# A change to a kernel

A Trainium2 kernel in Tile. Each change is traced through the code before it is run; then its result is given, and at the end why.

## The inputs

From the reference program:

~~~python
D_MODEL = 2048
BATCH = 1
SEQ = 256
DEPTH = 2
PLE_DIM = 256
D_FF = 4 * D_MODEL
EPS = 1e-6
NEG = -1e30
FORCE_BONUS = 1e6
LRU_WIDTH = D_MODEL // 2
LRU_HEADS = 16
LRU_HEAD_DIM = LRU_WIDTH // LRU_HEADS
CONV_WIDTH = 4
LRU_C = 8.0
POOL_WIDTH = D_MODEL // 2
POOL_WINDOWS = (2, 4, 8, 16)
POOL_GROUPS = len(POOL_WINDOWS)
POOL_GROUP_DIM = POOL_WIDTH // POOL_GROUPS
AB_IN = 2 * LRU_WIDTH + POOL_WIDTH
AB_MIX = LRU_WIDTH + POOL_WIDTH
N_HEADS = 16
HEAD_DIM = D_MODEL // N_HEADS
N_KV = 4
HPG = N_HEADS // N_KV
KV_WIDTH = N_KV * HEAD_DIM
CMP_LEN = 32
CMP_STRIDE = 16
CMP_HIDDEN = 512
SEL_LEN = 64
SEL_TOPN = 16
WINDOW = 512
N_BRANCH = 3
Q_BLOCK = 32
C_MIX = N_HEADS * HEAD_DIM
C_IN = C_MIX + 6 * KV_WIDTH + N_BRANCH * N_HEADS
N_EVEN = (DEPTH + 1) // 2
N_ODD = DEPTH // 2
HEAD_DIM_2 = 128
N_HEADS_2 = D_MODEL // HEAD_DIM_2
A_Q_HEADS = N_HEADS_2 // 2
A_KV_HEADS = A_Q_HEADS // 4
A_HALF_WINDOW = 128
B_HEADS = N_HEADS_2 - A_Q_HEADS
C_HEADS = N_HEADS_2
GRID_W = 64
def setup_inputs(seed=0):
    out = dict(first_inputs(seed))
    for name, value in second_inputs(seed + 1).items():
        if name != "x":
            out[name + "_2"] = value
    return out
def setup_inputs(seed=0):
    import zlib
    import numpy as np
    out = dict(_drawn_inputs(seed))
    spreads = {}
    factors = {'ab_conv_b': 3.252,
     'ab_b_rgate': 8.0,
     'ab_b_igate': 6.57,
     'c_cmp_pos_k': 8.0,
     'c_cmp_pos_v': 8.0,
     'ln_ple_g': 7.008,
     'ln_ab_2': 7.061,
     'sink_a_2': 8.0,
     'ln_c_2': 8.0,
     'rpb_c_2': 6.201,
     'ln_f_2': 2.854}
    for name, (base, spread) in spreads.items():
        noise = np.random.default_rng([zlib.crc32(name.encode()), seed]).standard_normal(out[name].shape)
        drawn = base * np.exp(spread * noise) if base else spread * noise
        out[name] = __import__('jax').numpy.asarray(drawn.astype(out[name].dtype))
    for name, factor in factors.items():
        out[name] = (out[name] * factor).astype(out[name].dtype)
    return out
~~~

## The kernel

This version passes the check below. Parts that the changes do not touch are left out, as marked.

~~~python
import numpy as np
import concourse.bass as bass
import concourse.tile as tile
from concourse import mybir
F32 = mybir.dt.float32
F32R = mybir.dt.float32r
AF = mybir.ActivationFunctionType
ALU = mybir.AluOpType
AX = mybir.AxisListType
D = 2048
T = 256
KC = D // 128
NEG = -1e30
LOOK = 4
# ... lines 15 to 20 stand in the diff
def unit_order(ns, nk, dn, dk, ks=None):
    first = ns[:dn]
    ks = list(range(nk)) if ks is None else ks
    out = [(k, n) for n in first for k in ks[:nk - dk]]
    out += [(k, n) for n in first for k in ks[nk - dk:]]
# ... lines 26 to 58 left out
class Gemm:
    def __init__(self, w, order, rhs, evac):
        self.w, self.rhs, self.evac = w, rhs, evac
        self.units = order
        self.last = {n: i for i, (k, n) in enumerate(order)}
        self.first = {}
        for i, (k, n) in enumerate(order):
            self.first.setdefault(n, i)
        self.ps = {}
        self.ready = lambda n: True
        assert len(order) % 16 == 0
        self.slabs = [(self, i) for i in range(len(order) // 16)]
class Builder:
    def __init__(self, tc, a, out, stop=None):
# ... lines 73 to 78 stand in the diff
    def act(self, out, in_, func=AF.Copy, **kw):
        self.nc.scalar.activation(out, in_, func, **kw)
    def tt(self, out, a, b, op):
        self.nc.vector.tensor_tensor(out, a, b, op)
    def stt(self, out, a, s, b, op0, op1):
        self.nc.vector.scalar_tensor_tensor(out, a, s, b, op0, op1)
    def ts(self, out, a, s1, s2=None, op0=ALU.mult, op1=None):
        if op1 is None:
            self.nc.vector.tensor_scalar(out, a, s1, None, op0)
        else:
# ... lines 89 to 95 stand in the diff
        t = self.scr.tile([128, T], F32, name="ev_t", tag="ev_t", bufs=3)
        self.tt(t, ps[:, T:2 * T], l, ALU.add)
        return t
    def spawn(self, gen):
        t = [gen, None]
        self.tasks.append(t)
        self.step(t)
    def tick(self):
        for t in list(self.tasks):
            self.step(t)
        while self.evacs and self.evacs[0][0].ready(self.evacs[0][1]):
# ... lines 107 to 131 stand in the diff
        self.slabs = stream
        self.raw = {}
# ... lines 134 to 137 left out
    def load(self, upto):
        while self.n_dma < min(upto, 2 * len(self.slabs)):
            g, i = self.slabs[self.n_dma // 2]
            q = self.n_dma % 2
            r = self.rawp.tile([128, 1024], F32, name="raw", tag="raw", bufs=NRAW)
            self.nc.sync.dma_start(r, g.w[2 * i + q])
            self.raw[self.n_dma] = r
            self.n_dma += 1
    def do_split(self, upto):
        while self.n_split < min(upto, 2 * len(self.slabs)):
            j = self.n_split
            self.load(j + NRAW)
# ... lines 150 to 159 stand in the diff
        for s in range(self.pos, self.pos + nslab):
            g, i = self.slabs[s]
# ... lines 162 to 173 stand in the diff
                        ui = i * 16 + h * 8 + u
                        k, n = g.units[ui]
                        if ui == g.first[n]:
# ... lines 177 to 180 left out
                        c = slice(u * 128, (u + 1) * 128)
                        st, la = ui == g.first[n], ui == g.last[n]
# ... lines 183 to 185 left out
                        else:
                            self.mm(ps, hi[:, c], x, start=st, stop=False)
                            self.mm(ps[:, T:2 * T], lo[:, c], x[:, 0:T], start=False, stop=False)
                        if la:
                            self.evacs.append((g, n))
                else:
                    g.emit(i, h, hi, lo)
        self.pos += nslab
    def norm_begin(self, gcol, dst, eps):
        s = self.scr.tile([128, T], F32, name="sumsq", tag="sumsq", bufs=2)
        return dict(g=gcol, dst=dst, eps=eps, sum=s, done=0, rstd=None)
    def sq_add(self, acc, x, first):
# ... lines 198 to 211 stand in the diff
            self.spawn(self.norm_end(st))
    def stat(self, acc, out):
        for t in range(2):
            self.mm(out[:, t:t + 1], acc[:, t * 128:(t + 1) * 128], self.ones[:, 0:1])
    def rsqrt(self, v):
        y = self.scr.tile([128, 2], F32, name="rs_y", tag="rs_y", bufs=2)
        u = self.scr.tile([128, 2], F32, name="rs_u", tag="rs_u", bufs=2)
        self.nc.gpsimd.tensor_tensor(y, v, self.mhalf, ALU.pow)
        for _ in range(2):
# ... lines 221 to 223 left out
            self.tt(y, y, u, ALU.mult)
        return y
    def spread(self, y):
        dg = self.scr.tile([128, T], F32, name="dg", tag="dg", bufs=1)
        for t in range(2):
            self.ts(dg[:, t * 128:(t + 1) * 128], self.ident, y[:, t:t + 1])
        yield
        yield
# ... lines 232 to 237 stand in the diff
    def norm_end(self, st):
        yield
# ... lines 240 to 245 stand in the diff
        st["rstd"] = yield from self.spread(y)
    def residual(self, n, ps, nxt):
        t = self.comb(ps)
        self.tt(self.h[:, n, :], self.h[:, n, :], t, ALU.add)
        if nxt is not None:
            self.norm_chunk(nxt, n)
    def tok_major(self, v, dst):
        yield
# ... lines 254 to 259 stand in the diff
        self.act(u, x, AF.Square)
        self.stt(u, u, 1.0 / GELU_C, x, ALU.add, ALU.mult)
        self.act(u, u, AF.Tanh, scale=GELU_S * GELU_C)
        return u
    def l0_setup(self, p):
# ... lines 265 to 267 left out
        nc.scalar.dma_start(self.icnt, a["pool_icnt"])
        self.a_all = p.tile([128, 4, T], F32, name="a_all", tag="a_all", bufs=1)
        self.v_all = p.tile([128, 4, T], F32, name="v_all", tag="v_all", bufs=1)
        self.i_all = p.tile([128, 4, T], F32, name="i_all", tag="i_all", bufs=1)
        self.hl = [None] * 8
        self.out_n = 0
        self.us = {}
        lam = self.vec("lam")
        def sm(name):
            return p.tile([128, 8], F32, name=name)
        ab, e, s, s2, acc = sm("sp_ab"), sm("sp_e"), sm("sp_s"), sm("sp_s2"), sm("sp_acc")
        self.act(ab, lam, AF.Abs)
        self.act(e, ab, AF.Exp, scale=-1.0)
        self.ts(s, e, 2.0, op0=ALU.add)
        nc.vector.reciprocal(s, s)
        self.tt(s, s, e, ALU.mult)
        self.tt(s2, s, s, ALU.mult)
# ... lines 285 to 292 left out
        self.ts(self.nsp, acc, -4.0)
        self.ts(self.psp, acc, 4.0)
        self.hbr, self.hbi = sm("hbr"), sm("hbi")
        self.ts(self.hbr, self.vec("b_r"), 0.5)
        self.ts(self.hbi, self.vec("b_i"), 0.5)
    def l0_evac(self, n, ps):
        rstd = self.norm["rstd"]
        t = self.comb(ps)
        p = self.p0
        if n < 8:
            xc = p.tile([128, 3 + T], F32, name="xc", tag="xc", bufs=2)
            self.nc.vector.memset(xc[:, 0:3], 0.0)
            self.tt(xc[:, 3:], t, rstd, ALU.mult)
            self.spawn(self.lru(n, xc))
        elif n >= 16:
            u = p.tile([128, 16 + T], F32, name="u", tag="u", bufs=3)
            self.nc.vector.memset(u[:, 0:16], 0.0)
            self.tt(u[:, 16:], t, rstd, ALU.mult)
            c = n - 16
            self.us[c] = u
            if c % 2:
                self.spawn(self.pool_group(c // 2, self.us.pop(c - 1), self.us.pop(c)))
        else:
            g = p.tile([128, T], F32, name="gt", tag="gt", bufs=2)
            self.tt(g, t, rstd, ALU.mult)
            self.spawn(self.lru_out(n - 8, g))
    def lru(self, c, xc):
        p = self.p0
        cv = p.tile([128, T], F32, name="cv", tag="cv", bufs=2)
        gw = p.tile([128, 2, 128], F32, name="gw", tag="gw", bufs=2)
# ... lines 323 to 335 stand in the diff
        self.act(th, ps[:, 0:T], AF.Tanh, scale=0.5, bias=self.hbr[:, s])
        self.act(ti, ps[:, T:2 * T], AF.Tanh, scale=0.5, bias=self.hbi[:, s])
# ... lines 338 to 346 stand in the diff
            self.act(self.v_all, self.v_all, AF.Sqrt, scale=0.25)
            yield
            for i in range(4):
                b = self.v_all[:, i, :]
                self.tt(b, b, self.i_all[:, i, :], ALU.mult)
                hl = self.i_all[:, i, :]
                self.nc.vector.tensor_tensor_scan(hl, self.a_all[:, i, :], b, 0.0, ALU.mult, ALU.add)
                self.hl[c - 3 + i] = hl
                yield
    def lru_out(self, c, g):
        yield (lambda: self.hl[c] is not None)
        th = self.gelu_parts(g, T, self.p0)
        yield
        self.stt(g, th, 1.0, g, ALU.add, ALU.mult)
# ... lines 361 to 366 stand in the diff
        self.nc.sync.dma_start(pw, self.a["pool_w"][g])
        ds = []
        for u in (u0, u1):
            cur, lo = u, 0
            for lev in range(g + 1):
                sh = 1 << lev
                lo += sh
                nx = p.tile([128, 16 + T], F32, name="pl", tag="pl", bufs=2)
                self.tt(nx[:, lo:], cur[:, lo:], cur[:, lo - sh:16 + T - sh], ALU.add)
                cur = nx
            d = p.tile([128, T], F32, name="pd", tag="pd", bufs=2)
            self.tt(d[:, 0:16], cur[:, 16:32], self.icnt[:, g, :], ALU.mult)
            self.tt(d[:, 0:16], d[:, 0:16], u[:, 16:32], ALU.subtract)
# ... lines 380 to 397 stand in the diff
        self.cmpT = [p.tile([128, 4, T], F32, name="kcT"), p.tile([128, 4, T], F32, name="vcT")]
        self.kcmp = self.vcmp = self.gates = None
        self.done1 = self.sc1 = 0
# ... lines 401 to 407 stand in the diff
    def l1_evac(self, n, ps):
        rstd = self.norm["rstd"]
        t = self.comb(ps)
        p = self.p1
        if n < 16:
            q = p.tile([128, T], F32, name="q", tag="q", bufs=4)
            self.stt(q, t, HD_SCALE, rstd, ALU.mult, ALU.mult)
            self.spawn(self.nsa_head(n, q))
# ... lines 416 to 427 left out
        else:
            gt = p.tile([128, T], F32, name="glt", tag="kvv", bufs=2)
# ... lines 430 to 437 left out
    def l1_v(self, g, w, d, v):
        yield from self.tok_major(d, v)
        self.kv[g, w] = v
    def l1_gates(self, gt):
        self.act(gt, gt, AF.Tanh, scale=0.5)
        self.ts(gt, gt, 0.5, 0.5, ALU.mult, ALU.add)
        yield
# ... lines 445 to 454 stand in the diff
            self.b, self.w, self.which = b, w, which
            self.slabs = [(self, i) for i in range(8)]
            self.ps = None
            self.st = {}
        def prep(self, i, h):
            b, p = self.b, self.b.p1
            l = i * 4 + h * 2
            src = b.cmpT[self.which]
            blk = p.tile([128, 2, 60], F32, name="blk", tag="blk", bufs=2)
            st = p.tile([128, 2, 128], F32R, name="bst", tag="bst", bufs=3)
            b.nc.vector.memset(st[:, :, 120:128].bitcast(F32), 0.0)
            for r in range(2):
                v = src[:, :, l + r:l + r + 225:16]
                b.ts(blk[:, r, :].rearrange("p (g n) -> p g n", g=4), v,
                     b.pos_kv[:, self.which, l + r:l + r + 1], op0=ALU.add)
            b.act(st[:, :, 0:60], blk)
            b.tt(st[:, :, 60:120], blk, st[:, :, 0:60].bitcast(F32), ALU.subtract)
            self.st[i, h] = st
        def emit(self, i, h, hi, lo):
            b = self.b
            st = self.st.pop((i, h))
            for q in range(2):
# ... lines 477 to 480 left out
                c = slice(q * 512, (q + 1) * 512)
                b.mm(self.ps, st[:, q, :], hi[:, c], start=l == 0, stop=False)
                b.mm(self.ps, st[:, q, :], lo[:, c], start=False, stop=l == 31)
            if i == 7 and h == 1:
# ... lines 485 to 491 stand in the diff
            b.act(cs, self.ps)
            b.n_open -= 1
            yield
# ... lines 495 to 500 stand in the diff
            yield
            b.stt(x, th, 1.0, x, ALU.add, ALU.mult)
            b.ts(x, x, 0.5)
            yield
            ps = b.psum.tile([128, 512], F32, name="sc", tag="sc", bufs=2)
# ... lines 506 to 511 stand in the diff
            else:
                for g in range(4):
# ... lines 514 to 519 stand in the diff
    def nsa_head(self, h, q):
        p, g, nc = self.p1, h // 4, self.nc
        yield (lambda: self.kcmp is not None and self.vcmp is not None and self.gates is not None
               and all((g, w) in self.kv for w in range(4)) and self.sc1 == h and self.done1 >= h - 2)
        bias = p.tile([128, 414], F32, name="biash", tag="biash", bufs=2)
        nc.sync.dma_start(bias, self.a["nsa_bias"][h])
        P = p.tile([128, 2, 384], F32, name="P1", tag="P1", bufs=2)
# ... lines 527 to 532 stand in the diff
            self.mm(sc[:, 0:128], q[:, 0:128], k[:, 0:128])
            self.mm(sc[:, 128:384], q[:, 128:256], k)
# ... lines 535 to 573 stand in the diff
            nc.tensor.transpose(ps[:, 0:128], P[:, br, 0:128], self.ident)
# ... lines 575 to 583 stand in the diff
        self.mm(o, self.vcmp[:, g, :], pct, start=True, stop=False)
        for br in range(2):
# ... lines 586 to 595 stand in the diff
        p, nc = self.p2, self.nc
        yield (lambda: vready() and self.started2 == h)
        self.started2 += 1
        bias = p.tile([128, 512], F32, name="bias2", tag="bias2", bufs=2)
        nc.sync.dma_start(bias, bias_src)
        v = v()
# ... lines 602 to 621 stand in the diff
        nc.vector.reciprocal(den, den)
        for t in range(2):
            c = slice(t * T, (t + 1) * T)
            self.ts(P[:, c], P[:, c], den[:, t:t + 1])
        yield
        ps = self.psum.tile([128, 512], F32, name="pt", tag="pt", bufs=2)
        for t in range(2):
# ... lines 629 to 640 stand in the diff
        self.done2 += 1
    def v2_make(self, key, d):
        v = self.p2.tile([128, 2, 128], F32, name="v2", tag="v2", bufs=3)
        yield from self.tok_major(d, v)
        self.vs2[key] = v
    def z_out(self, h, z):
        th = self.p2.tile([128, T], F32, name="zth", tag="zth", bufs=3)
        self.act(th, z, AF.Tanh, scale=0.5)
        yield (lambda: h in self.o2)
        self.stt(z, th, 1.0, z, ALU.add, ALU.mult)
# ... lines 651 to 656 stand in the diff
        if scale is None:
            self.tt(d, t, self.norm["rstd"], ALU.mult)
        else:
            self.stt(d, t, scale, self.norm["rstd"], ALU.mult, ALU.mult)
        return d
    def ab2_evac(self, n, ps):
        if n < 8 or 12 <= n < 20:
            q = self.put2(n, ps, "q2", 3, HD_SCALE)
            if n < 8:
# ... lines 666 to 672 stand in the diff
            self.ks2[("a", n - 8) if n < 10 else ("b", n - 20)] = self.put2(n, ps, "k2", 3)
        elif n < 12 or n < 36:
            d = self.put2(n, ps, "v2t", 2)
            self.spawn(self.v2_make(("a", n - 10) if n < 12 else ("b", n - 28), d))
        else:
            z = self.put2(n, ps, "z2", 5)
            self.spawn(self.z_out(n - 36, z))
# ... lines 680 to 694 left out
        def f(n, ps):
            t = self.comb(ps)
            self.tt(t, t, self.norm["rstd"], ALU.mult)
            self.stt(t, t, 0.0, t, ALU.max, ALU.mult)
            self.split(hid[n], t)
        return f
    def vec(self, name):
        o, n = VEC[name]
        return self.vecs[:, o:o + n]
    def phase(self, tasks_name, nslab):
        self.run(nslab)
    def build(self):
        from contextlib import ExitStack
        tc, nc, a = self.tc, self.nc, self.a
        with ExitStack() as ctx:
            const = ctx.enter_context(tc.tile_pool(name="const", bufs=1))
            self.scr = ctx.enter_context(tc.tile_pool(name="scr", bufs=2))
            self.rawp = ctx.enter_context(tc.tile_pool(name="rawp", bufs=NRAW))
# ... lines 713 to 715 left out
            bufA = [const.tile([128, 512], F32R, name=f"A{k}") for k in range(KC)]
            bufB = [const.tile([128, 512], F32R, name=f"B{k}") for k in range(KC)]
            self.ident = const.tile([128, 128], F32, name="ident")
            self.ones = const.tile([128, 128], F32, name="ones")
            self.mhalf = const.tile([128, 2], F32, name="mhalf")
            self.vecs = const.tile([128, VEC_N], F32, name="vecs")
# ... lines 722 to 724 left out
            gl0 = gemm("w_l0_in", "l0_in", bufA, self.l0_evac)
# ... lines 726 to 735 left out
            gt0 = gemm("w_gate0", "ffn", bufA, None)
            gl1 = gemm("w_l1_in", "l1_in", bufB, self.l1_evac)
            cmpk, cmpv = Builder.Compress(self, a["w_cmp"][0], 0), Builder.Compress(self, a["w_cmp"][1], 1)
            gl1o = gemm("w_l1_out", "out", bufA, None)
            f1 = ffn(1, bufB, bufA)
            pj1 = Gemm(a["w_proj1"], ORDERS["proj"], lambda k: self.px[k], None)
            gt1 = gemm("w_gate1", "ffn", bufB, None)
            gab = gemm("w_ab2_in", "ab2_in", bufA, self.ab2_evac)
            gabo = gemm("w_ab2_out", "out", bufB, None)
            gc = gemm("w_c2_in", "c2_in", bufA, self.c2_evac)
            gco = gemm("w_c2_out", "out", bufB, None)
            l1 = gl1.slabs[:4]
            cs = cmpk.slabs + cmpv.slabs
            for i, s in enumerate(gl1.slabs[4:]):
                l1.append(s)
                if i < len(cs):
                    l1.append(cs[i])
            stream = gl0.slabs + gl0o.slabs
            for g in f0:
                stream = stream + g.slabs
            stream = stream + pj0.slabs + gt0.slabs + l1 + gl1o.slabs
            for g in f1:
                stream = stream + g.slabs
            stream = stream + pj1.slabs + gt1.slabs + gab.slabs + gabo.slabs + gc.slabs + gco.slabs
            self.stream_init(stream)
            nc.scalar.dma_start(self.vecs, a["vecs"])
            for i in range(4):
                eng = nc.scalar if i % 2 == 0 else nc.gpsimd
                eng.dma_start(self.h[:, i * 4:(i + 1) * 4, :], a["xT"][:, i * 4:(i + 1) * 4, :])
            self.load(NRAW)
            nc.gpsimd.dma_start(self.ident, a["ident"])
            nc.vector.memset(self.ones, 1.0)
            nc.vector.memset(self.mhalf, -0.5)
            def load_p(i, p):
                self.px = [p.tile([128, 512], F32R, name=f"px{k}") for k in range(2)]
                t = p.tile([128, 2, T], F32, name="pT")
                nc.sync.dma_start(t, a["pT"][i])
                for k in range(2):
                    self.split(self.px[k], t[:, k, :])
            def set_ready(g, st, more=None):
                g.ready = lambda n: st["rstd"] is not None and (more is None or more(n))
            def mlp(i, X, st, nxt_g, nxt_eps, gs, p):
                self.norm = st
                hid = bufB if X is bufA else bufA
# ... lines 780 to 795 left out
            def ple(i, st, pj, gt, done, p, last):
# ... lines 797 to 806 left out
                def ge2(n, t):
                    yield
                    self.stt(t, t, 1.0, proj[:, n, :], ALU.add, ALU.mult)
                    hn = self.h[:, n, :]
                    self.stt(hn, t, 0.5, hn, ALU.mult, ALU.add)
                    done(n)
                pj.evac = pe
                gt.evac = ge
# ... lines 815 to 824 stand in the diff
            self.norm = st
            set_ready(gl0, st)
            self.y = bufB
            with tc.tile_pool(name="l0", bufs=1) as p:
                self.l0_setup(p)
                self.run(24)
                nst = self.norm_begin(self.vec("g_mlp0"), bufA, 1e-6)
                gl0o.evac = lambda n, ps: self.residual(n, ps, nst)
                self.run(3)
                assert not [t for t in self.tasks]
            self.run(13)
            with tc.tile_pool(name="ple0", bufs=1) as p:
                nst = mlp(0, bufA, nst, "g_ple0", 1e-6, f0, p)
                n1 = self.norm_begin(self.vec("g_mix1"), bufB, 1e-6)
                ple(0, nst, pj0, gt0, lambda n: self.norm_chunk(n1, n), p, lambda: n1["done"] == KC)
# ... lines 840 to 842 left out
            with tc.tile_pool(name="l1", bufs=1) as p:
# ... lines 844 to 853 left out
            s1 = self.scr.tile([128, T], F32, name="sumsq", tag="sumsq", bufs=2)
            na = self.norm_begin(self.vec("g_ab2"), bufA, 1e-5)
            cnt = [0]
            fin = {}
# ... lines 858 to 867 stand in the diff
                    self.spawn(double_norm())
            def double_norm():
                yield
                yield
# ... lines 872 to 877 stand in the diff
                self.ts(m2, ps[:, 2:4], 1.0 / D)
                y1 = self.rsqrt(v)
                v2 = self.scr.tile([128, 2], F32, name="rs_v", tag="rs_v", bufs=2)
                self.tt(m2, m2, y1, ALU.mult)
                self.tt(m2, m2, y1, ALU.mult)
                self.ts(v2, m2, 1e-5, op0=ALU.add)
                y2 = self.rsqrt(v2)
                self.tt(y2, y2, y1, ALU.mult)
# ... lines 886 to 896 left out
            with tc.tile_pool(name="b2", bufs=1) as p:
# ... lines 898 to 911 left out
                def last(n, ps):
                    self.residual(n, ps, None)
                    hn = self.h[:, n, :]
                    self.sq_add(s, hn, c2[0] == 0)
                    c2[0] += 1
                    self.act(hn, hn, AF.Copy, scale=self.vec("g_f2")[:, n:n + 1])
# ... lines 918 to 920 left out
            ps = self.psum.tile([128, 512], F32, name="sc", tag="sc", bufs=2)
# ... lines 922 to 932 left out
            for i in range(4):
                for k in range(4 * i, 4 * i + 4):
                    eng = nc.gpsimd if k % 4 == 3 else nc.vector
                    eng.tensor_tensor(self.h[:, k, :], self.h[:, k, :], r, ALU.mult)
                nc.sync.dma_start(self.out[:, 4 * i:4 * i + 4, :], self.h[:, 4 * i:4 * i + 4, :])
    def drain_tasks(self):
# ... lines 939 to 944 stand in the diff
VEC_N = 0
for _n, _c in ([(f"g_{x}", 16) for x in ("mix0", "mix1", "mlp0", "mlp1", "ple0", "ple1", "fin", "ab2", "c2", "f2")]
               + [("lam", 8), ("b_r", 8), ("b_i", 8), ("cb", 8), ("cw0", 8), ("cw1", 8), ("cw2", 8), ("cw3", 8),
                  ("pscale", 8), ("sink", 8)]):
# ... lines 949 to 963 left out
def _consts():
# ... lines 965 to 971 left out
    dc = t[:, None] - (np.arange(15)[None, :] * 16 + 31)
    neg = f(NEG)
    mult = (np.abs(rel) <= 64).astype(int) + (rel % 4 == 0) + (rel % 16 == 0)
    for h in range(16):
        b = np.where(rel >= 0, -slopes[h] * rel.astype(f), neg).astype(f)
        bc = np.where(dc >= 0, -slopes[h] * dc.astype(f), neg).astype(f)
        nsa.append(np.concatenate([b[:128, :128], b[128:, :], bc[:128], bc[128:]], axis=1))
        bb = -slopes[h] * np.abs(rel).astype(f)
        if h < 8:
            bb = np.where(np.abs(rel) <= 128, bb, neg)
# ... lines 982 to 988 stand in the diff
    icnt = np.stack([f(1) / np.minimum(t[:16] + 1, w).astype(f) for w in (2, 4, 8, 16)])
    return dict(
        ident=np.eye(128, dtype=f), nsa_bias=np.stack(nsa), ab_bias=np.stack(ab),
        cmp_valid=np.ascontiguousarray(val), st2=st2,
        pool_icnt=np.ascontiguousarray(np.broadcast_to(icnt[None], (128, 4, 16))),
    )
def _layout(i):
# ... lines 996 to 1018 left out
    gw = np.zeros((128, 16, 128), f)
# ... lines 1020 to 1032 left out
    vec = np.zeros((128, VEC_N), f)
# ... lines 1034 to 1040 left out
    dc = np.clip(c[None, :] - c[:, None] + 15, 0, 30)
    c0 = np.clip(c - 8, 0, 48)
# ... lines 1043 to 1059 left out
~~~

## The check

Each version is built for the chip and then run in the instruction-level simulator with its race detector on. The run must end, and the outputs must be finite and agree with the reference within bounds. A version can fail by a data race, a semaphore race, a deadlock, NaN or inf, wrong values, a read of memory that it has not written, or a refusal by the build. The simulator fills memory that was never written with NaN and refuses most reads of bytes that still belong to an earlier tile. Tile gives a tile its slot at its first write; tiles of one tag take their slots in the order in which the code first writes them, while other ready work may be reordered; a deadlock over slots is found when the kernel is built.

## Change 1, to the kernel above

~~~diff
--- before.py
+++ after.py
@@ -15,6 +15,7 @@
 NRAW = 6
 NSPLIT = 5
 NMM = 3
+LATE = "late"
 GELU_C = 0.044715
 GELU_S = 0.7978845608028654
 HD_SCALE = 128 ** -0.5
@@ -73,6 +74,7 @@
         self.tc, self.nc, self.a, self.out, self.stop = tc, tc.nc, a, out, stop
         self.tasks = []
         self.evacs = []
+        self.lates = []
         self.n_open = 0
     def mm(self, out, lhsT, rhs, start=True, stop=True):
         self.nc.tensor.matmul(out, lhsT, rhs, start=start, stop=stop)
@@ -89,7 +91,7 @@
             self.nc.vector.tensor_scalar(out, a, s1, s2, op0, op1)
     def split(self, dst, src):
         self.act(dst[:, 0:T], src)
-        self.tt(dst[:, T:2 * T], src, dst[:, 0:T].bitcast(F32), ALU.subtract)
+        self.lates.append(lambda: self.tt(dst[:, T:2 * T], src, dst[:, 0:T].bitcast(F32), ALU.subtract))
     def comb(self, ps):
         l = self.scr.tile([128, T], F32, name="ev_l", tag="ev_l", bufs=2)
         self.act(l, ps[:, 0:T])
@@ -107,25 +109,36 @@
             g, n = self.evacs.pop(0)
             g.evac(n, g.ps.pop(n))
             self.n_open -= 1
-    def step(self, t):
-        if t[1] is None or t[1]():
+    def late(self):
+        while self.lates:
+            f = self.lates.pop(0)
+            if callable(f):
+                f()
+            else:
+                self.step(f, True)
+    def step(self, t, again=False):
+        if again or t[1] is None or (t[1] is not LATE and t[1]()):
             try:
                 t[1] = next(t[0])
+                if t[1] is LATE:
+                    self.lates.append(t)
             except StopIteration:
                 self.tasks.remove(t)
     def room(self):
         n = 0
         while self.n_open >= NMM:
             self.tick()
+            self.late()
             n += 1
             assert n < 100
         self.n_open += 1
     def busy(self):
-        return bool(self.evacs or self.tasks)
+        return bool(self.evacs or self.tasks or self.lates)
     def drain(self):
         n = 0
         while self.busy():
             self.tick()
+            self.late()
             n += 1
             assert n < 1000
     def stream_init(self, stream):
@@ -150,10 +163,8 @@
             r = self.raw.pop(j)
             hi = self.splp.tile([128, 1024], F32R, name="whi", tag="whi", bufs=NSPLIT)
             lo = self.splp.tile([128, 1024], F32R, name="wlo", tag="wlo", bufs=NSPLIT)
-            for q in range(2):
-                c = slice(q * 512, (q + 1) * 512)
-                self.act(hi[:, c], r[:, c])
-                self.tt(lo[:, c], r[:, c], hi[:, c].bitcast(F32), ALU.subtract)
+            self.act(hi, r)
+            self.tt(lo, r, hi.bitcast(F32), ALU.subtract)
             self.his[j], self.los[j] = hi, lo
             self.n_split += 1
     def run(self, nslab):
@@ -162,12 +173,13 @@
             for h in range(2):
                 j = 2 * s + h
                 self.do_split(j + 1)
+                if s + 1 < len(self.slabs):
+                    g2, i2 = self.slabs[s + 1]
+                    if not isinstance(g2, Gemm):
+                        g2.prep(i2, h)
                 self.tick()
                 self.do_split(j + LOOK)
-                if s + (h + 1) // 2 < len(self.slabs):
-                    g2, i2 = self.slabs[s + (h + 1) // 2]
-                    if not isinstance(g2, Gemm):
-                        g2.prep(i2, (h + 1) % 2)
+                self.late()
                 hi, lo = self.his.pop(j), self.los.pop(j)
                 if isinstance(g, Gemm):
                     for u in range(8):
@@ -198,14 +210,16 @@
         if first:
             self.act(acc, x, AF.Square)
         else:
-            q = self.scr.tile([128, T], F32, name="sq", tag="sq", bufs=2)
+            q = self.scr.tile([128, T], F32, name="sq", tag="sq", bufs=3)
             self.act(q, x, AF.Square)
-            self.tt(acc, acc, q, ALU.add)
+            self.lates.append(lambda: self.tt(acc, acc, q, ALU.add))
+    def operand(self, d, h, g):
+        self.act(d[:, 0:T], h, AF.Copy, scale=g)
+        self.lates.append(lambda: self.stt(d[:, T:2 * T], h, g, d[:, 0:T].bitcast(F32), ALU.mult, ALU.subtract))
     def norm_chunk(self, st, k, src=None):
         h = self.h[:, k, :] if src is None else src
         d, g = st["dst"][k], st["g"][:, k:k + 1]
-        self.act(d[:, 0:T], h, AF.Copy, scale=g)
-        self.stt(d[:, T:2 * T], h, g, d[:, 0:T].bitcast(F32), ALU.mult, ALU.subtract)
+        self.operand(d, h, g)
         self.sq_add(st["sum"], h, st["done"] == 0)
         st["done"] += 1
         if st["done"] == KC:
@@ -232,6 +246,7 @@
         ps = self.psum.tile([128, 512], F32, name="sc", tag="sc", bufs=2)
         for t in range(2):
             self.mm(ps[:, t * 128:(t + 1) * 128], self.ones, dg[:, t * 128:(t + 1) * 128])
+        yield LATE
         r = self.scr.tile([128, T], F32, name="rstd", tag="rstd", bufs=2)
         self.act(r, ps[:, 0:T])
         return r
@@ -240,6 +255,7 @@
         yield
         ps = self.psum.tile([128, 512], F32, name="sc", tag="sc", bufs=2)
         self.stat(st["sum"], ps)
+        yield LATE
         v = self.scr.tile([128, 2], F32, name="rs_v", tag="rs_v", bufs=2)
         self.ts(v, ps[:, 0:2], 1.0 / D, st["eps"], ALU.mult, ALU.add)
         y = self.rsqrt(v)
@@ -254,6 +270,7 @@
         ps = self.psum.tile([128, 512], F32, name="sc", tag="sc", bufs=2)
         for t in range(2):
             self.nc.tensor.transpose(ps[:, t * 128:(t + 1) * 128], v[:, t * 128:(t + 1) * 128], self.ident)
+        yield LATE
         self.act(dst, ps[:, 0:T])
     def gelu_parts(self, x, n, pool, tag="ge_u"):
         u = pool.tile([128, n], F32, name="ge_u", tag=tag, bufs=2)
@@ -323,13 +340,15 @@
         self.nc.sync.dma_start(gw, self.a["lru_gates"][c])
         s = slice(c, c + 1)
         self.act(cv, xc[:, 0:T], AF.Identity, scale=self.vec("cw0")[:, s], bias=self.vec("cb")[:, s])
+        yield LATE
         for k in range(1, 4):
             self.stt(cv, xc[:, k:k + T], self.vec(f"cw{k}")[:, s], cv, ALU.mult, ALU.add)
         yield
+        yield (lambda: self.out_n >= 4 * (c // 4))
         ps = self.psum.tile([128, 512], F32, name="sc", tag="sc", bufs=2)
         self.mm(ps[:, 0:T], gw[:, 0, :], cv)
         self.mm(ps[:, T:2 * T], gw[:, 1, :], cv)
-        yield (lambda: self.out_n >= 4 * (c // 4))
+        yield LATE
         q = c % 4
         th = p.tile([128, T], F32, name="th_r", tag="th_r", bufs=2)
         ti = p.tile([128, T], F32, name="th_i", tag="th_i", bufs=2)
@@ -338,9 +357,10 @@
         av, vv, iv = self.a_all[:, q, :], self.v_all[:, q, :], self.i_all[:, q, :]
         self.act(av, th, AF.Exp, scale=self.nsp[:, s], bias=self.nsp[:, s])
         self.act(th, th, AF.Tanh, scale=self.psp[:, s], bias=self.psp[:, s])
+        a2 = p.tile([128, T], F32, name="a2", tag="a2", bufs=2)
+        self.act(a2, av, AF.Square)
+        yield
         self.stt(iv, ti, 1.0, cv, ALU.add, ALU.mult)
-        a2 = p.tile([128, T], F32, name="a2", tag="a2", bufs=1)
-        self.act(a2, av, AF.Square)
         self.stt(vv, a2, 1.0, th, ALU.add, ALU.mult)
         if q == 3:
             yield
@@ -361,6 +381,7 @@
         self.stt(g, g, 0.5, self.hl[c], ALU.mult, ALU.mult)
         self.split(self.y[c], g)
         self.out_n += 1
+        yield LATE
     def pool_group(self, g, u0, u1):
         p = self.p0
         pw = p.tile([128, 4, 128], F32, name="pw", tag="pw", bufs=2)
@@ -380,18 +401,18 @@
             self.stt(d[:, 16:], cur[:, 32:], 1.0 / (2 << g), u[:, 32:], ALU.mult, ALU.subtract)
             ds.append(d)
             yield
+        yield
         ps = self.psum.tile([128, 512], F32, name="sc", tag="sc", bufs=2)
         for j in range(2):
             for k in range(2):
                 self.mm(ps[:, j * T:(j + 1) * T], pw[:, k * 2 + j, :], ds[k], start=k == 0, stop=k == 1)
-        yield
+        yield LATE
         for j in range(2):
             c = g * 2 + j
             sc = self.vec("pscale")[:, c:c + 1]
             y = self.y[8 + c]
             x = ps[:, j * T:(j + 1) * T]
-            self.act(y[:, 0:T], x, AF.Copy, scale=sc)
-            self.stt(y[:, T:2 * T], x, sc, y[:, 0:T].bitcast(F32), ALU.mult, ALU.subtract)
+            self.operand(y, x, sc)
     def l1_setup(self, p):
         self.p1 = p
         self.kv = {}
@@ -401,7 +422,7 @@
         nc = self.nc
         self.pos_kv = p.tile([128, 2, 32], F32, name="pos_kv")
         self.st2 = p.tile([128, 60], F32, name="st2")
-        self.valid = p.tile([128, 30], F32, name="cvalid")
+        self.valid = p.tile([128, 2], F32, name="cvalid")
         nc.scalar.dma_start(self.pos_kv, self.a["cmp_pos"])
         nc.scalar.dma_start(self.st2, self.a["st2"])
         nc.scalar.dma_start(self.valid, self.a["cmp_valid"])
@@ -445,10 +466,12 @@
         ps = self.psum.tile([128, 512], F32, name="sc", tag="sc", bufs=2)
         for t in range(2):
             self.nc.tensor.transpose(ps[:, t * 128:(t + 1) * 128], gt[:, t * 128:(t + 1) * 128], self.ident)
+        yield LATE
         gates = self.p1.tile([128, 16, 3, 2], F32, name="gates")
         for t in range(2):
             src = ps[:, t * 128:t * 128 + 48].rearrange("p (b h) -> p h b", b=3)
             self.nc.vector.tensor_copy(gates[:, :, :, t], src)
+            self.ts(gates[:, :, 0, t], gates[:, :, 0, t], self.valid[:, t:t + 1])
         self.gates = gates
     class Compress:
         def __init__(self, b, w, which):
@@ -485,7 +508,7 @@
                 b.spawn(self.finish())
         def finish(self):
             b, p = self.b, self.b.p1
-            yield
+            yield LATE
             cs = p.tile([128, 512], F32, name="cs", tag="P1", bufs=2)
             w2 = p.tile([128, 4, 128], F32, name="w2", tag="w2", bufs=1)
             b.nc.sync.dma_start(w2, b.a["cmp_w2"][self.which])
@@ -495,6 +518,7 @@
             ps = b.psum.tile([128, 512], F32, name="sc", tag="sc", bufs=2)
             for f in range(4):
                 b.mm(ps[:, f * 60:(f + 1) * 60], cs[:, f * 128:(f + 1) * 128], b.st2)
+            yield LATE
             x = p.tile([128, 240], F32, name="cx", tag="P1", bufs=2)
             b.act(x, ps[:, 0:240])
             th = b.gelu_parts(x, 240, p, "P1")
@@ -506,6 +530,7 @@
             if self.which == 0:
                 for f in range(4):
                     b.mm(ps[:, 0:60], w2[:, f, :], x[:, f * 60:(f + 1) * 60], start=f == 0, stop=f == 3)
+                yield LATE
                 d = p.tile([128, 60], F32, name="kcmp")
                 b.act(d, ps[:, 0:60])
                 b.kcmp = d
@@ -514,6 +539,7 @@
                     for f in range(4):
                         b.mm(ps[0:15, g * 128:(g + 1) * 128], x[:, f * 60 + g * 15:f * 60 + (g + 1) * 15],
                              w2[:, f, :], start=f == 0, stop=f == 3)
+                yield LATE
                 d = p.tile([15, 4, 128], F32, name="vcmp")
                 b.act(d, ps[0:15, :])
                 b.vcmp = d
@@ -527,6 +553,7 @@
         pc = p.tile([128, 30], F32, name="pc1", tag="pc1", bufs=2)
         mx = p.tile([128, 6], F32, name="mx1", tag="mx1", bufs=2)
         den = p.tile([128, 6], F32, name="den1", tag="den1", bufs=2)
+        tiles = ((0, 128), (128, 384))
         for br in range(2):
             k = self.kv[g, 2 * br]
             sc = self.psum.tile([128, 512], F32, name="sc", tag="sc", bufs=2)
@@ -535,39 +562,29 @@
             if br == 0:
                 for t in range(2):
                     self.mm(sc[:, 384 + 16 * t:399 + 16 * t], q[:, t * 128:(t + 1) * 128], self.kcmp[:, g * 15:(g + 1) * 15])
-            yield
-            for t, (c0, c1) in enumerate(((0, 128), (128, 384))):
-                i = 2 + 2 * br + t
-                nc.vector.tensor_tensor_reduce(P[:, br, c0:c1], sc[:, c0:c1], bias[:, c0:c1], 1.0, NEG,
-                                               ALU.add, ALU.max, accum_out=mx[:, i:i + 1])
+            yield LATE
+            jobs = [(2 + 2 * br + t, P[:, br, c0:c1], sc[:, c0:c1], bias[:, c0:c1]) for t, (c0, c1) in enumerate(tiles)]
             if br == 0:
-                self.tt(pc.rearrange("p (t n) -> p t n", t=2), sc[:, 384:416].rearrange("p (t n) -> p t n", t=2)[:, :, 0:15],
-                        bias[:, 384:414].rearrange("p (t n) -> p t n", t=2), ALU.add)
-                nc.vector.tensor_reduce(mx[:, 0:2], pc.rearrange("p (t n) -> p t n", t=2), AX.X, ALU.max)
-            lo = 0 if br == 0 else 4
-            hi = 2 * br + 4
-            self.ts(mx[:, lo:hi], mx[:, lo:hi], -1.0)
-            for t, (c0, c1) in enumerate(((0, 128), (128, 384))):
-                i = 2 + 2 * br + t
-                self.act(P[:, br, c0:c1], P[:, br, c0:c1], AF.Exp, bias=mx[:, i:i + 1], accum_out=den[:, i:i + 1])
+                jobs += [(t, pc[:, t * 15:(t + 1) * 15], sc[:, 384 + 16 * t:399 + 16 * t], bias[:, 384 + 15 * t:399 + 15 * t])
+                         for t in range(2)]
+            for i, o, x, bb in jobs:
+                nc.vector.tensor_tensor_reduce(o, x, bb, -1.0, -NEG, ALU.add, ALU.min, accum_out=mx[:, i:i + 1])
+            for i, o, x, bb in jobs:
+                self.act(o, o, AF.Exp, scale=-1.0, bias=mx[:, i:i + 1], accum_out=den[:, i:i + 1])
             if br == 0:
-                for t in range(2):
-                    self.act(pc[:, t * 15:(t + 1) * 15], pc[:, t * 15:(t + 1) * 15], AF.Exp, bias=mx[:, t:t + 1])
+                yield
         self.sc1 += 1
         yield
-        self.tt(pc, pc, self.valid, ALU.mult)
-        nc.vector.tensor_reduce(den[:, 0:2], pc.rearrange("p (t n) -> p t n", t=2), AX.X, ALU.add)
-        self.ts(den, den, 1e-30, op0=ALU.max)
         nc.vector.reciprocal(den, den)
         self.tt(den, den, self.gates[:, h, :, :].rearrange("p b t -> p (b t)"), ALU.mult)
-        for t in range(2):
-            self.ts(pc[:, t * 15:(t + 1) * 15], pc[:, t * 15:(t + 1) * 15], den[:, t:t + 1])
+        pc3 = pc.rearrange("p (t n) -> p t n", t=2)
+        self.tt(pc3, pc3, den[:, 0:2].unsqueeze(2).to_broadcast([128, 2, 15]), ALU.mult)
         for br in range(2):
-            for t, (c0, c1) in enumerate(((0, 128), (128, 384))):
+            for t, (c0, c1) in enumerate(tiles):
                 i = 2 + 2 * br + t
                 self.ts(P[:, br, c0:c1], P[:, br, c0:c1], den[:, i:i + 1])
         yield
-        pts = []
+        pts, pss = [], []
         pct = p.tile([15, T], F32, name="pct", tag="pct", bufs=2)
         for br in range(2):
             ps = self.psum.tile([128, 512], F32, name="pt", tag="pt", bufs=2)
@@ -575,9 +592,12 @@
             nc.tensor.transpose(ps[:, 128:256], P[:, br, 128:256], self.ident)
             nc.tensor.transpose(ps[:, 256:384], P[:, br, 256:384], self.ident)
             nc.tensor.transpose(ps[0:15, 384:512], pc[:, br * 15:(br + 1) * 15], self.ident)
+            pss.append(ps)
+        yield LATE
+        for br in range(2):
             pt = p.tile([128, 384], F32, name="PT1", tag="PT1", bufs=2)
-            self.act(pt, ps[:, 0:384])
-            self.act(pct[:, br * 128:(br + 1) * 128], ps[0:15, 384:512])
+            self.act(pt, pss[br][:, 0:384])
+            self.act(pct[:, br * 128:(br + 1) * 128], pss[br][0:15, 384:512])
             pts.append(pt)
         yield
         o = self.psum.tile([128, T], F32, name="pv", tag="pv", bufs=1)
@@ -586,10 +606,13 @@
             v = self.kv[g, 2 * br + 1]
             self.mm(o, v[:, 0, :], pts[br][:, 0:256], start=False, stop=False)
             self.mm(o[:, 128:256], v[:, 1, :], pts[br][:, 256:384], start=False, stop=br == 1)
+        self.done1 += 1
+        yield LATE
         self.split(self.y[h], o)
-        self.done1 += 1
     def attn_setup(self, p):
         self.p2 = p
+        self.nsink = p.tile([128, 8], F32, name="nsink")
+        self.ts(self.nsink, self.vec("sink"), -1.0)
         self.o2 = {}
         self.z2 = {}
     def attn_head(self, h, q, k, v, bias_src, sink, vready):
@@ -602,20 +625,19 @@
         sc = self.psum.tile([128, 512], F32, name="sc", tag="sc", bufs=2)
         for t in range(2):
             self.mm(sc[:, t * T:(t + 1) * T], q[:, t * 128:(t + 1) * 128], k)
-        yield
+        yield LATE
         P = p.tile([128, 512], F32, name="P2", tag="P2", bufs=2)
         mx = p.tile([128, 2], F32, name="mx2", tag="mx2", bufs=2)
         den = p.tile([128, 2], F32, name="den2", tag="den2", bufs=2)
         for t in range(2):
             c = slice(t * T, (t + 1) * T)
-            nc.vector.tensor_tensor_reduce(P[:, c], sc[:, c], bias[:, c], 1.0, NEG if sink is None else sink,
-                                           ALU.add, ALU.max, accum_out=mx[:, t:t + 1])
-        self.ts(mx, mx, -1.0)
+            nc.vector.tensor_tensor_reduce(P[:, c], sc[:, c], bias[:, c], -1.0, -NEG if sink is None else self.nsink[:, sink:sink + 1],
+                                           ALU.add, ALU.min, accum_out=mx[:, t:t + 1])
         for t in range(2):
             c = slice(t * T, (t + 1) * T)
-            self.act(P[:, c], P[:, c], AF.Exp, bias=mx[:, t:t + 1], accum_out=den[:, t:t + 1])
+            self.act(P[:, c], P[:, c], AF.Exp, scale=-1.0, bias=mx[:, t:t + 1], accum_out=den[:, t:t + 1])
         if sink is not None:
-            self.act(mx, mx, AF.Exp, bias=sink)
+            self.act(mx, mx, AF.Exp, bias=self.vec("sink")[:, sink:sink + 1])
         yield
         if sink is not None:
             self.tt(den, den, mx, ALU.add)
@@ -629,12 +651,14 @@
             for kk in range(2):
                 nc.tensor.transpose(ps[:, kk * T + t * 128:kk * T + (t + 1) * 128],
                                     P[:, t * T + kk * 128:t * T + (kk + 1) * 128], self.ident)
+        yield LATE
         pt = p.tile([128, 512], F32, name="PT2", tag="PT2", bufs=2)
         self.act(pt, ps)
         yield
         o = self.psum.tile([128, T], F32, name="pv", tag="pv", bufs=1)
         for kk in range(2):
             self.mm(o, v[:, kk, :], pt[:, kk * T:(kk + 1) * T], start=kk == 0, stop=kk == 1)
+        yield LATE
         ot = p.tile([128, T], F32, name="o2", tag="o2", bufs=6)
         self.act(ot, o)
         self.o2[h] = ot
@@ -651,6 +675,7 @@
         self.stt(z, z, 0.5, self.o2.pop(h), ALU.mult, ALU.mult)
         self.split(self.y[h], z)
         self.z_done += 1
+        yield LATE
     def put2(self, n, ps, tag, bufs, scale=None):
         t = self.comb(ps)
         d = self.p2.tile([128, T], F32, name=tag, tag=tag, bufs=bufs)
@@ -666,7 +691,7 @@
                 h, key = n, ("a", n // 4)
             else:
                 h, key = n - 4, ("b", n - 12)
-            sink = self.vec("sink")[:, h:h + 1] if h < 8 else None
+            sink = h if h < 8 else None
             self.spawn(self.attn_head(h, q, self.ks2[key], lambda: self.vs2[key], self.a["ab_bias"][h], sink,
                                       lambda: key in self.vs2))
         elif n < 10 or 20 <= n < 28:
@@ -815,10 +840,9 @@
                 set_ready(gt, st)
                 self.run(2)
                 self.run(16)
-                while self.evacs:
+                while self.evacs or self.lates or not last():
                     self.tick()
-                while not last():
-                    self.tick()
+                    self.late()
             st = self.norm_begin(self.vec("g_mix0"), bufA, 1e-6)
             for k in range(KC):
                 self.norm_chunk(st, k)
@@ -858,10 +882,8 @@
             def last_ple(n):
                 hn = self.h[:, n, :]
                 self.sq_add(s1, hn, cnt[0] == 0)
-                self.ts(hn, hn, self.vec("g_fin")[:, n:n + 1])
-                d, g = bufA[n], na["g"][:, n:n + 1]
-                self.act(d[:, 0:T], hn, AF.Copy, scale=g)
-                self.stt(d[:, T:2 * T], hn, g, d[:, 0:T].bitcast(F32), ALU.mult, ALU.subtract)
+                self.act(hn, hn, AF.Copy, scale=self.vec("g_fin")[:, n:n + 1])
+                self.operand(bufA[n], hn, na["g"][:, n:n + 1])
                 self.sq_add(na["sum"], hn, cnt[0] == 0)
                 cnt[0] += 1
                 if cnt[0] == KC:
@@ -872,6 +894,7 @@
                 ps = self.psum.tile([128, 512], F32, name="sc", tag="sc", bufs=2)
                 self.stat(s1, ps)
                 self.stat(na["sum"], ps[:, 2:4])
+                yield LATE
                 v = self.scr.tile([128, 2], F32, name="rs_v", tag="rs_v", bufs=2)
                 self.ts(v, ps[:, 0:2], 1.0 / D, 1e-6, ALU.mult, ALU.add)
                 m2 = self.scr.tile([128, 2], F32, name="rs_m", tag="rs_m", bufs=1)
@@ -939,6 +962,7 @@
         n = 0
         while self.tasks:
             self.tick()
+            self.late()
             n += 1
             assert n < 1000
 VEC = {}
@@ -982,7 +1006,7 @@
         else:
             bb = np.where(mult > 0, bb + np.log(np.maximum(mult, 1)).astype(f), neg)
         ab.append(qmajor(bb.astype(f)))
-    val = (dc >= 0).astype(f).reshape(2, 128, 15).transpose(1, 0, 2).reshape(128, 30)
+    val = (t >= 31).astype(f).reshape(2, 128).T
     st2 = np.zeros((128, 60), f)
     st2[np.arange(60), np.arange(60)] = 1
     st2[60 + np.arange(60), np.arange(60)] = 1
~~~

### Trace

1. The hunks in order.
- `LATE`, `lates`: a list of deferred emissions.
- `split`: its second half (`dst[:, T:2*T]`) goes into `lates`.
- `late`, `step`, `room`, `busy`, `drain`: flush and scheduling of that list.
- `do_split`: one 1024-wide `act` and `tt` per tile instead of two of 512.
- `run`: `prep` moves before `tick`, now for slab `s + 1`, same `h`; `late()` follows the second `do_split`.
- `sq_add`: tag `sq` 2 to 3 buffers, add deferred; `operand` is new.
- `spread`, `norm_end`, `tok_major`, `lru`, `lru_out`, `pool_group`, `l1_gates`, `finish`: `yield LATE` added; `a2` goes from 1 to 2 buffers.
- `valid`: [128, 30] to [128, 2], multiplied into `gates`.
- `nsa_head`, `attn_head`: negated scores with `ALU.min`; `nsink` is new; sink becomes an index.
- `z_out`, ple drain, `last_ple`, `double_norm`, `drain_tasks`, `val`: matching edits.

2. Deferred closures. Could a lambda bind a later value? `split`, `operand` and `sq_add` capture their own call's `dst`, `src`, `d`, `h`, `g`, `acc`, `q`, so each call has its own. In `run`, the order is `tick`, `do_split`, `late()`, then the matmuls, so the second half of an operand is emitted before any matmul of that round. `room` pairs `tick` with `late` too.

3. Could `h` change between `operand` and its flush? `last_ple` scales `hn` before `operand`, and nothing prints a write of `hn` before `late()`. In `last`, `sq_add(s, hn, ...)` emits its Square at once, before `act(hn, hn, ...)`; the deferred add reads only `q` and `acc`. Closed.

4. The startup loop calls `norm_chunk` 16 times with no flush: 15 `q` tiles over 3 slots. Does that lock? The 4th Square needs `tt(acc, acc, q)` of the first, which depends on the first Square, the first `act(acc, ...)` and nothing later. That add is ready work and may be moved forward. The dependency chain runs only from older to newer tiles, so there is no cycle. The statistic: `norm_end` stops at its first `yield` in `spawn`, at its second in the first tick, then `late()` emits all adds; `stat` follows on the next tick.

5. `step` with LATE. `tick` skips a task whose `t[1] is LATE`; `late` resumes it by `again`. A continuation that calls `split` appends to `lates` inside the `while`, so it flushes in the same call. A task that ends is removed by `StopIteration`. Closed.

6. `lru`. The wait on `out_n` now precedes the `sc` tile, so no PSUM slot is held during the wait. `a2` grows by 1 KiB per partition. Three evacuations in one tick may write a third `xc` over two slots; its `memset` waits for `stt` on the first, which depends only on `cv` of the first. No cycle.

7. Softmax signs. `tensor_tensor_reduce(o, x, bb, -1.0, -NEG, ALU.add, ALU.min, ...)` gives o = -(x+bb) and mx = -max; `Exp` with `scale=-1.0, bias=mx` gives exp(s - max). For the sink, mx = min(-s, -sink), and `Exp(mx + sink)` matches. Rows with t < 31 have o near 1e30 and mx 1e30, so exp(0) = 1 and the sum is 15; the gate is zeroed by `valid`. `nsink` is written in `attn_setup`. The [P, 1] scale and bias operands are legal by the ScalarE page of the Trainium skill. Values close.

8. `prep` against its source. `prep` reads `v = src[:, :, l + r:l + r + 225:16]` with `src = b.cmpT[self.which]`: all four groups of [128, 4, T]. The writer of `cmpT` is `l1_evac` (its lines are left out), one column tile of 128 outputs per group, each evacuated from a finished accumulation. Which round first reads it? The stream is `l1 = gl1.slabs[:4]`, then slab 4, then `cs[0]`. Call these positions 0 to 5; position 5 is `cmpk` slab 0.

9. Old rounds. `s + (h + 1) // 2` equals 5 first at s = 4, h = 1, and `prep(0, 0)` came after that round's `tick`. Ticks at (4,0) and (4,1) had both run.

10. New rounds. `g2, i2 = self.slabs[s + 1]` equals position 5 at s = 4, h = 0, and `g2.prep(i2, h)` stands before `self.tick()`. The last tick before it at round level is the one at (3,1), which precedes the matmuls of (3,1).

11. Can all four key groups be evacuated by then? Each column tile takes KC = 16 units, and a slab is 16 units, 8 per half. Four tiles need 64 units, indices 0 to 63 at the earliest. Index 63 is slab 3, h = 1, u = 7. So whatever order `ORDERS["l1_in"]` gives, the last of the four tiles cannot finish before the last unit of round (3,1). Only there does `if la: self.evacs.append((g, n))` run for it.

12. Could a tick fall between that append and the new `prep`? `room` ticks only when a new column tile opens, before its first unit; u = 7 is the last unit of the half, and no later unit exists in the round. The next statements are `do_split(j + 1)`, which only splits weights, and then `prep`. The evacuation is popped in the `tick` after it. Calls to `run` inside the l1 block are left out; only a drain placed exactly after slab 3 would change this, and nothing printed suggests one.

13. Effect. At (4,0) `b.ts(blk[:, r, :]..., v, ...)` for l = 0 and 1 is emitted with at least one `cmpT` group still without a writer. Tile derives dependencies from the order in which accesses are traced, so the evacuation's write, traced later, becomes a write after the read and cannot supply the data. The read therefore takes bytes of `kcT` that were never written, either NaN or left from an earlier tile's use of that space. At (4,1), `prep(0, 1)` comes after the (4,0) tick, so it is fine; `cmpv` starts 16 slabs later and is not affected. The fault holds on every schedule.

14. `bst` with 3 buffers: two preps are outstanding when a compress slab starts, and the next slab is a `Gemm`, so the count fits. The `finish` tiles in tag `P1` use `cs`, `x` and `th` in turn, with `cs` released by its matmuls before `th`. No cycle.

15. Weighing. The deferred emission, sign changes and gates close. The moved `prep` reads one group of `cmpT` before its evacuation is even emitted; step 11's count makes this independent of the hidden order. NaN or wrong values in the output would follow if the read were let through, but the read itself comes first. The forecast is a read of unwritten memory in the first half of the key compression.

Verdict before the run: it reads memory that it has not written, or goes out of bounds (chance of passing: 6 in 100).

### Result

The version deadlocked.

~~~text
DeadlockException: Deadlock detected!
Tile sq_142 (needed by I-143, InstActivation from kernel.py::82) is waiting for a slot of tag 'sq' (without tag= or offset=, a tile's tag is its name) of pool 'scr' (bufs=3); all of that tag's slots are held by sq_133, sq_136, sq_139.
Tile raw_230 (needed by I-231, InstDMACopy from kernel.py::156) is waiting for a slot of tag 'raw' (without tag= or offset=, a tile's tag is its name) of pool 'rawp' (bufs=6); all of that tag's slots are held by raw_114, raw_116, raw_118, raw_120, raw_122, raw_124.
If the tiles on a line above must be live at the same time, raise bufs= for their tag or give some of them another tag.
  line 1078, in kernel: with tile.TileContext(nc) as tc:
~~~

## Trying a fix

Tag `sq` has three slots, held by sq_133, sq_136 and sq_139; sq_142 needs a fourth. The startup loop calls `norm_chunk` 16 times. Chunk 0 squares into `acc`, chunks 1 to 3 fill the slots, and chunk 4 asks again. Change 1 put each releasing `tt(acc, acc, q)` into `lates`, flushed only after `l0_setup` and the first splits. raw_230 is likely the consequence, as weight splits share ScalarE with the blocked Square. The adds must be emitted between chunks, where extra slots would only move the limit. `last_ple` repeats the slip: two `sq_add` calls each, and `NMM` = 3 columns can meet in one tick, so four tiles. Separately, steps 10 to 12 hold: the first `prep` precedes the tick that evacuates its source.

~~~diff
--- before.py
+++ after.py
@@ -174,10 +174,10 @@
                 j = 2 * s + h
                 self.do_split(j + 1)
+                self.tick()
+                self.do_split(j + LOOK)
                 if s + 1 < len(self.slabs):
                     g2, i2 = self.slabs[s + 1]
                     if not isinstance(g2, Gemm):
                         g2.prep(i2, h)
-                self.tick()
-                self.do_split(j + LOOK)
                 self.late()
                 hi, lo = self.his.pop(j), self.los.pop(j)
@@ -847,4 +847,5 @@
             for k in range(KC):
                 self.norm_chunk(st, k)
+                self.late()
             self.norm = st
             set_ready(gl0, st)
@@ -882,4 +883,5 @@
             def last_ple(n):
                 hn = self.h[:, n, :]
+                self.late()
                 self.sq_add(s1, hn, cnt[0] == 0)
                 self.act(hn, hn, AF.Copy, scale=self.vec("g_fin")[:, n:n + 1])
~~~

At startup each add follows its Square before the next `sq` tile is asked for, and `last_ple` holds at most two. Elsewhere at most three columns add one tile each per tick. The moved `prep` follows the evacuations and still precedes its `emit` by a slab. `late` now also runs inside `tick`, which may resume a waiting task earlier; the running one is never in `lates`. Left-out evacuations and slot orders of other tags remain the risk. Chance of passing: 71 in 100.

The patched version deadlocked.

~~~text
DeadlockException: Deadlock detected!
Tile cv_473 (needed by I-476, InstActivation from kernel.py::82) is waiting for a slot of tag 'cv' (without tag= or offset=, a tile's tag is its name) of pool 'l0' (bufs=2); all of that tag's slots are held by cv_394, cv_405.
Tile raw_523 (needed by I-524, InstDMACopy from kernel.py::156) is waiting for a slot of tag 'raw' (without tag= or offset=, a tile's tag is its name) of pool 'rawp' (bufs=6); all of that tag's slots are held by raw_299, raw_338, raw_363, raw_409, raw_438, raw_477.
If the tiles on a line above must be live at the same time, raise bufs= for their tag or give some of them another tag.
  line 1080, in kernel: with tile.TileContext(nc) as tc:
~~~

### A second try, on top of the first

The startup block of `sq` is gone; a later one shows. cv_394 and cv_405 belong to two columns evacuated in one tick t; cv_473, for I-476, to a third evacuated at t+2. raw_523 is likely a consequence, its splits sharing ScalarE. `lru` last reads `cv` in `stt(iv, ti, 1.0, cv, ...)`. Before change 1 that came in the task half of tick t+2, ahead of the evacuation. Now the tap flush ends at a plain `yield`, t+1 only reaches the `out_n` wait, t+2 emits the matmuls, its `late` the activations, and t+3 the read. The third `cv` thus stands ahead of the activations that free the first two. The read can move into the flush, without the spare tick. A wait on `out_n` may still end beside an evacuation in a column order that is left out, so `cv` gets a third slot; `a2` can return its own.

~~~diff
--- before.py
+++ after.py
@@ -336,5 +336,5 @@
     def lru(self, c, xc):
         p = self.p0
-        cv = p.tile([128, T], F32, name="cv", tag="cv", bufs=2)
+        cv = p.tile([128, T], F32, name="cv", tag="cv", bufs=3)
         gw = p.tile([128, 2, 128], F32, name="gw", tag="gw", bufs=2)
         self.nc.sync.dma_start(gw, self.a["lru_gates"][c])
@@ -344,5 +344,4 @@
         for k in range(1, 4):
             self.stt(cv, xc[:, k:k + T], self.vec(f"cw{k}")[:, s], cv, ALU.mult, ALU.add)
-        yield
         yield (lambda: self.out_n >= 4 * (c // 4))
         ps = self.psum.tile([128, 512], F32, name="sc", tag="sc", bufs=2)
@@ -358,7 +357,6 @@
         self.act(av, th, AF.Exp, scale=self.nsp[:, s], bias=self.nsp[:, s])
         self.act(th, th, AF.Tanh, scale=self.psp[:, s], bias=self.psp[:, s])
-        a2 = p.tile([128, T], F32, name="a2", tag="a2", bufs=2)
+        a2 = p.tile([128, T], F32, name="a2", tag="a2", bufs=1)
         self.act(a2, av, AF.Square)
-        yield
         self.stt(iv, ti, 1.0, cv, ALU.add, ALU.mult)
         self.stt(vv, a2, 1.0, th, ALU.add, ALU.mult)
~~~

The matmuls now come at t+1 and the last reads of `cv` and `a2` in its flush, before the evacuation at t+2. The pool's total equals that of change 1, since `cv` takes the 1 KiB per partition that `a2` gives back. The scans come no later than before the change, so `lru_out` waits no longer. Unseen column orders, the extra `yield` in `pool_group` and slots of later phases may still hide another deadlock, which keeps the odds near even. Chance of passing: 54 in 100.

The patched version passed the check.

The run confirms the two slot repairs together, with no hunk tested alone and no run on a chip. The patch cures both, giving up the plain `yield` between the taps and the `out_n` wait, the tick between activations and `stt(iv, ...)`, and `a2`'s second slot. The first try's "must" is too strong: fifteen `sq` slots would have held the startup loop's tiles, if the pool has the space. "so four tiles" holds only with the first column; later three make six. "the activations that free the first two": the `stt` frees them. With another column order, three `lru` evacuations in one tick could still block `xc`. The order is left out; that the build passes suggests that no three meet in it.

## Why change 1 failed

Before change 1 the add followed its Square directly, so two slots sufficed. The second run shows the same rule for a reader behind ticks: a `yield` or `LATE` before the last read can let evacuations open further tiles first. Before change 1 the read of `cv` stood in the same resumption as the activations before it.

On a chip. The build stops while the instructions are being ordered, so no program exists and nothing reaches a chip.

The trace in hindsight. Step 4 reached the right place and count, "15 `q` tiles over 3 slots", then closed it with "That add is ready work and may be moved forward". It assumed that a later-traced add may pass the Square that waits for its slot; the message refutes that for this kernel, whose written order `tc.manual_schedule()` fixes on each engine. Step 15 repeats the error when it says that the deferred emission closes.

Step 6 weighed `sc`, `a2` and `xc` in `lru` but never counted the ticks for which `cv` stays held, and the second run deadlocked there. Its "No cycle" for a third `xc` over two slots rests on the refuted idea too: if three such evacuations do fall in one tick, the `stt` that frees the first `xc` stands after `yield LATE`.

Steps 8 to 13 forecast a read of unwritten `cmpT`. Their count holds: four tiles need 64 units, four slabs. Both failing builds stopped before anything ran, and the patched version has `prep` behind the tick, so no run tested that fault.

To carry over. Under `tc.manual_schedule()`, when a tile's only or last reader is moved into a deferred list or behind another `yield`, count for every caller, loops with no flush included, how many tiles of the tag are written before that reader is emitted, and compare with `bufs`; do not count on a later-traced reader being moved ahead of the write that waits for the slot.
